# A change to a kernel

A Trainium2 kernel in raw Bass. Each change is traced through the code before it is run; then its result is given, and at the end why.

## The inputs

From the reference program:

~~~python
D_MODEL = 1024
BATCH = 1
SEQ = 1024
DEPTH = 1
PLE_DIM = 256
EPS = 1e-6
GLA_HEADS = 4
GLA_DK = 64
GLA_DV = 128
GLA_RANK = 16
GLA_TAU = 16.0
GLA_CHUNK = 64
GLA_WIDTH = GLA_HEADS * GLA_DV
NSA_HEADS = 8
NSA_KV_HEADS = 2
NSA_GROUP = NSA_HEADS // NSA_KV_HEADS
NSA_DH = 64
NSA_WIDTH = NSA_HEADS * NSA_DH
NSA_KVW = NSA_KV_HEADS * NSA_DH
CMP_LEN = 32
CMP_STRIDE = 16
CMP_HIDDEN = 2 * NSA_DH
SLC_BLOCK = 64
SLC_TOPN = 16
WINDOW = 512
Q_BLOCK = 128
N_BRANCH = 3
ROPE_THETA = 500000.0
ROPE_DIM = NSA_DH // 4
MIX_WIDTH = GLA_WIDTH + NSA_WIDTH
SPLIT_SIZES = [
    GLA_HEADS * GLA_DK,
    GLA_HEADS * GLA_DK,
    GLA_WIDTH,
    GLA_RANK,
    GLA_WIDTH,
    NSA_WIDTH,
    NSA_KVW, NSA_KVW,
    NSA_KVW, NSA_KVW,
    NSA_KVW, NSA_KVW,
    NSA_HEADS * N_BRANCH,
    NSA_WIDTH,
]
IN_WIDTH = int(sum(SPLIT_SIZES))
SPLIT_POINTS = [int(v) for v in np.cumsum(SPLIT_SIZES)[:-1]]
kernel_name = "hymba_gla_nsa_sandwich_ple"
_drawn_inputs = setup_inputs
def setup_inputs(seed: int = 0) -> dict:
    key = jax.random.key(seed)
    ks = jax.random.split(key, 24)
    f32 = jnp.float32
    def nrm(k, shape, scale):
        return jax.random.normal(k, shape, f32) * scale
    def gain(k, shape):
        return 1.0 + 0.01 * jax.random.normal(k, shape, f32)
    L = DEPTH
    return {
        "x": nrm(ks[0], (BATCH, SEQ, D_MODEL), 1.0),
        "p": nrm(ks[1], (DEPTH, BATCH, SEQ, PLE_DIM), 1.0),
        "pre_norm": gain(ks[2], (L, D_MODEL)),
        "w_in": nrm(ks[3], (L, D_MODEL, IN_WIDTH), D_MODEL ** -0.5),
        "gla_a_up": nrm(ks[4], (L, GLA_RANK, GLA_HEADS * GLA_DK), GLA_RANK ** -0.5),
        "gla_a_bias": nrm(ks[5], (L, GLA_HEADS * GLA_DK), 0.1),
        "gla_out_norm": gain(ks[6], (L, GLA_DV)),
        "cmp_pos_k": nrm(ks[7], (L, CMP_LEN, NSA_DH), 0.02),
        "cmp_w1_k": nrm(ks[8], (L, CMP_LEN * NSA_DH, CMP_HIDDEN), (CMP_LEN * NSA_DH) ** -0.5),
        "cmp_w2_k": nrm(ks[9], (L, CMP_HIDDEN, NSA_DH), CMP_HIDDEN ** -0.5),
        "cmp_pos_v": nrm(ks[10], (L, CMP_LEN, NSA_DH), 0.02),
        "cmp_w1_v": nrm(ks[11], (L, CMP_LEN * NSA_DH, CMP_HIDDEN), (CMP_LEN * NSA_DH) ** -0.5),
        "cmp_w2_v": nrm(ks[12], (L, CMP_HIDDEN, NSA_DH), CMP_HIDDEN ** -0.5),
        "w_out": nrm(ks[13], (L, MIX_WIDTH, D_MODEL), MIX_WIDTH ** -0.5),
        "post_norm": gain(ks[14], (L, D_MODEL)),
        "ple_proj": nrm(ks[15], (L, PLE_DIM, D_MODEL), PLE_DIM ** -0.5),
        "ple_gate": nrm(ks[16], (L, D_MODEL, D_MODEL), D_MODEL ** -0.5),
        "ple_norm": gain(ks[17], (L, D_MODEL)),
    }
def setup_inputs(seed=0):
    import zlib
    import numpy as np
    out = dict(_drawn_inputs(seed))
    spreads = {}
    factors = {'pre_norm': 4.432,
     'gla_out_norm': 46.924,
     'cmp_pos_k': 90.107,
     'cmp_pos_v': 157.159,
     'post_norm': 124.55,
     'ple_norm': 200.0,
     'gla_a_bias': 2.776}
    for name, (base, spread) in spreads.items():
        noise = np.random.default_rng([zlib.crc32(name.encode()), seed]).standard_normal(out[name].shape)
        drawn = base * np.exp(spread * noise) if base else spread * noise
        out[name] = __import__('jax').numpy.asarray(drawn.astype(out[name].dtype))
    for name, factor in factors.items():
        out[name] = (out[name] * factor).astype(out[name].dtype)
    return out
~~~

## The kernel

This version passes the check below. Parts that the changes do not touch are left out, as marked.

~~~python
from contextlib import ExitStack
import numpy as np
import concourse.bass as bass
from concourse import mybir
F32 = mybir.dt.float32
F32R = mybir.dt.float32r
BF16 = mybir.dt.bfloat16
U16 = mybir.dt.uint16
# ... lines 9 to 14 stand in the diff
KD = DM // P
EPS = 1e-6
GH, GDK, GDV, RANK = 4, 64, 128, 16
NH, NKV, DH = 8, 2, 64
GRP = NH // NKV
CLEN, CSTR = 32, 16
NCMP = (SEQ - CLEN) // CSTR + 1
CROWS = SEQ // CSTR + NCMP
WINDOW = 512
WT = WINDOW // P + 1
# ... lines 25 to 33 left out
M_WIN, M_CMP = SEQ, SEQ + WT * P
M_END = M_CMP + NCMP + 7 * 8 + 1
def shape_constants():
# ... lines 37 to 53 left out
    low = 0xF14A
# ... lines 55 to 72 left out
def build_program(nc, a):
    chunks = chunk_plan()
    cidx = {c[0]: i for i, c in enumerate(chunks)}
    piece0 = [sum(c[2] for c in chunks[:i]) for i in range(len(chunks) + 1)]
# ... lines 77 to 85 left out
    def sb(name, shape, dt, at):
        return nc.alloc_sbuf_tensor_at(name, shape, dt, offset=at)
# ... lines 88 to 92 left out
    R6 = region(32)
# ... lines 94 to 116 left out
    def sm(name, shape, dt=F32, size=4):
        n = size
        for s in shape[1:]:
            n *= s
        at = small[0]
        small[0] += (n + 31) // 32 * 32
        assert small[0] <= R8 + int(7.9 * 1024)
        return sb(name, shape, dt, at)
    CT = sm("consts", [P, C_END])
    gpre = sm("pre_gain", [P, KD])
    st = sm("stats", [P, 3, 8])
    st2 = sm("stats_gated", [P, 3, 8])
    GT = sm("gates", [P, NT, NH, 3])
    VC = sm("vc_hi_lo", [P, NKV, P], F32R)
    KCN = sm("kc_tok", [P, NKV, DH])
# ... lines 132 to 137 stand in the diff
    HC = sb("cmp_h", [P, 2, P], F32, R6 + 16384)
    HCT = sb("cmp_hT", [P, 2, 128], F32, R6 + 17408)
    SC = sb("cmp_sig", [P, 2, P], F32, R6 + 18432)
    GAU = sb("gla_a_up", [P, 256], F32, R4 + 20480)
    GGN = sb("gla_gain", [P, GDV], F32, R4 + 21504)
    GBI = sb("gla_bias", [P, 2], F32, R4 + 22016)
    GLS = sb("gla_softplus", [P, 2, SEQ], F32, R6)
# ... lines 145 to 159 left out
    QS = sb("qT_hi_lo", [P, NH, SEQ], F32R, R1)
    K1 = sb("kT_hi_hi", [P, 4, SEQ], F32R, R1 + 32768)
    K2 = sb("kT_lo_lo", [P, 4, SEQ], F32R, R1 + 49152)
    PSL = sb("p_slc", [P, 2, GRP, SEQ], F32, R3)
    PWN = sb("p_win", [P, 2, GRP, WT * P], F32, R4)
# ... lines 165 to 172 stand in the diff
    MGh = sb("mix_glaT_hi", [P, 4, SEQ], F32R, R1)
    MGl = sb("mix_glaT_lo", [P, 4, SEQ], F32R, R1 + 16384)
    MNh = sb("mix_nsaT_hi", [P, 4, SEQ], F32R, R6)
    MNl = sb("mix_nsaT_lo", [P, 4, SEQ], F32R, R6 + 16384)
    H = sb("h_tok", [P, NT, DM], F32, R1 + 32768)
# ... lines 178 to 190 left out
    PSUM = ctx.enter_context(nc.psum_tensor("psum", [P, 8, 512], F32))
    def bank(i):
        return PSUM[:, i, :]
    def sem(name):
        return ctx.enter_context(nc.semaphore(name))
# ... lines 196 to 231 left out
    s_mk = sem("masks_in")
# ... lines 233 to 259 left out
    s_gend = sem("gla_end")
    s_qtr = sem("qk_turned")
    s_qhi = sem("qk_hi")
    s_qlo = sem("qk_lo")
    s_qk = sem("scores")
# ... lines 265 to 270 stand in the diff
    s_pt = sem("probs_turned")
    s_phi = sem("pT_hi_made")
    s_plo = sem("pT_lo_made")
    s_pv = sem("pv_done")
    s_ob = sem("o_half_copied")
# ... lines 276 to 317 left out
    def wait_read(eng, c, b):
        eng.wait_ge(s_eva if reader(c, b) == "A" else s_evd, read_count[c, b])
    def wait_chunk_read(eng, c):
        last = {reader(c, b): b for b in range(chunks[c][3])}
        for b in last.values():
            wait_read(eng, c, b)
# ... lines 324 to 332 left out
    def wait_used(eng, i):
        c, k = piece[i]
        if k < final_piece(c):
            eng.wait_ge(s_wused, used_count[i])
        elif k == chunks[c][2] - 1:
            eng.wait_ge(s_bank, bank0[c + 1])
        else:
            eng.wait_ge(s_bank, bank0[c] + 4)
# ... lines 341 to 356 left out
    EARLY = 4
    TRING, ORING = 2, 2
    steps = [(kv, qt, br) for kv in range(NKV) for qt in qorder[kv] for br in range(3)]
    def span(qt, br):
        if br == 0:
            return 0, NCMP
        n = qt + 1 if br == 1 else min(qt + 1, WT)
        return (qt + 1 - n) * P, n * P
    units = []
    first_unit = []
    for s, (kv, qt, br) in enumerate(steps):
# ... lines 368 to 374 stand in the diff
        + [(kind, h, 1) for hs in ((0, 1), (2, 3)) for kind in "qk" for h in (hs if kind == "q" else (hs[0] // 2, hs[0] // 2 + 2))]
    first_half = 9
    stack_bank = [4, 5, 0, 2, 4, 5, 4, 5, 4] + [1, 3] * 4
    gate_bank = {"nzA": (1, 3, 0, 2), "nzB": (1, 3, 6, 7)}
    def buffer_free(s):
        if s < 6:
            return 0
        late = EARLY <= s // 3 < EARLY + 2 and s % 3 == 1
        return first_unit[s - 5 + late]
    def stacks_needed(step):
        kv, qt, br = step
        if qt >= NT // 2:
            return len(stacks)
        last = [("q", 2 * kv + 1, 0), ("c", 0, 0) if br == 0 else ("k", (br - 1) * NKV + kv, 0)]
        return max(stacks.index(x) for x in last) + 1
    def attention_timeline():
        ops, after = {}, {}
# ... lines 392 to 404 left out
        for u, (kind, _, half) in enumerate(stacks):
            before = [v for v in range(u) if stack_bank[v] == stack_bank[u]]
            ops["stack_turn", u] = "P", {"q": 450, "k": 1130, "c": 450}[kind], 0
            after["stack_turn", u] = [("stack_lo", v) for v in before[-1:]] \
                + [("gate_mm", KD - 1), ("gate_mul", u % 2)] * half
            ops["stack_hi", u] = "A", {"q": 1220, "k": 500, "c": 280}[kind], 0
            after["stack_hi", u] = [("stack_turn", u)]
            ops["stack_lo", u] = "V", {"q": 1420, "k": 600, "c": 280}[kind], 0
# ... lines 413 to 436 stand in the diff
            after["low", u] = [("high", u)]
            ops["values", u] = "P", 430, s
            after["values", u] = [("low", u), ("output", j - ORING), ("gate_mul", 3)]
        for j in range(2 * NT):
            ops["half", j] = "A", 600, 3 * j + 2
# ... lines 442 to 449 stand in the diff
        while len(line) < len(ops):
            best = None
            for rank, kind in enumerate(kinds):
                if not queue[kind]:
                    continue
                op = kind, queue[kind][0]
                deps = [d for d in after[op] if d in ops]
                if any(d not in end for d in deps):
                    continue
                eng, dur, s = ops[op]
# ... lines 460 to 464 left out
            eng, dur, _ = ops[op]
# ... lines 466 to 469 left out
    timeline = attention_timeline()
    scaled = {"V": s_normd, "A": s_norma, "P": s_norm}
    def probs(s):
        kv, qt, br = steps[s]
        if br == 2 and s // 3 < EARLY:
            return PSL[:, (s // 3) % 2, :, 512:1024]
        return (PCM, PSL, PWN)[br][:, (s // 3) % 2]
    def spread(copy, b):
        n, half = divmod(b - 2, 2)
        ps, t0 = bank(b), half * 512
        for kv in range(NKV):
# ... lines 481 to 487 left out
    def _(sp):
# ... lines 489 to 527 left out
        for i in range(piece0[1], piece0[cidx["woA"]]):
# ... lines 529 to 533 left out
            if i == piece0[cidx["nzB"]] + 4:
                sp.wait_ge(s_qtr, 4)
                sp.dma_start(MK[:], a["masks"]).then_inc(s_mk, 16)
# ... lines 537 to 557 left out
    def _(pe):
        pe.wait_ge(s_const, 32)
        for half in range(2):
# ... lines 561 to 569 left out
        def project(name, tokens, ready=None, begin=0):
            c = cidx[name]
            _, moving, kt, banks, _ = chunks[c]
            cuts = [(0, 48), (48, 176), (176, 304)] if name == "ag" else \
                [(m * P, (m + 1) * P) for m in range(4)]
            for k in range(kt):
# ... lines 576 to 578 left out
                kk, col = divmod(k, 2) if name in wide else (k, 0)
                first, final = kk == 0, k >= final_piece(c)
                xh, xl = tokens(kk)
                for b in range(4 * col, 4 * col + 4) if name in wide else range(banks):
# ... lines 583 to 588 left out
                    if moving:
                        lo, hi = cuts[b if name in gate_bank else b // 2]
                        ts = slice(0, 512) if name in gate_bank else slice(b % 2 * 512, b % 2 * 512 + 512)
                        ops = ((wh[:, lo:hi], xh[:, ts]), (wh[:, lo:hi], xl[:, ts]), (wl[:, lo:hi], xh[:, ts]))
                        out = bank(gate_bank[name][b] if name in gate_bank else b)[0:hi - lo, :]
                    else:
                        t = place(c, b)[0] if name in wide else b
                        ts = slice(t * P, t * P + P)
                        ops = ((xh[:, ts], wh), (xh[:, ts], wl), (xl[:, ts], wh))
# ... lines 598 to 724 left out
        def gate_piece(k):
# ... lines 726 to 729 left out
            for b in range(4):
                if k == 0 and b < 2:
                    wait_read(pe, cidx["nzA"], b)
                elif k == 0:
                    pe.wait_ge(s_oge, gate_bank["nzB"][b] + 1)
# ... lines 735 to 742 left out
        def stack_turn(u):
            kind, h, half = stacks[u]
            before = [v for v in range(u) if stack_bank[v] == stack_bank[u]]
            if before:
                pe.wait_ge(s_qlo, before[-1] + 1)
            elif half:
                wait_read(pe, cidx["nzB"], u - first_half)
# ... lines 750 to 753 left out
            for i in range(4):
# ... lines 755 to 758 left out
                elif kind == "k":
                    for r in (slice(0, 64), slice(64, 128)):
                        mm = pe.matmul(bank(stack_bank[u])[r, i * P:(i + 1) * P], KSW[:, t, h], ident,
                                       start=True, stop=True)
            if kind == "c":
                for kv in range(NKV):
                    for r in (slice(0, 64), slice(64, 128)):
# ... lines 766 to 790 stand in the diff
            kv, qt, br = steps[s]
            if i == 0:
                for e in sorted(set(scaler[br])):
                    pe.wait_ge(scaled[e], scaled_count(e, s))
            if u >= TRING:
                pe.wait_ge(s_plo, u - TRING + 1)
            else:
                pe.wait_ge(s_qlo, first_half)
# ... lines 799 to 802 left out
            mm.then_inc(s_pt, 1)
        def values(u):
            s, i = units[u]
            kv, qt, br = steps[s]
            first = br == 0
# ... lines 808 to 811 left out
            elif first:
                wait_read(pe, cidx["nzB"], 2 + j)
            pe.wait_ge(s_plo, u + 1)
            n = NCMP if br == 0 else P
            v = VC[0:n, kv] if br == 0 else VS[:, span(qt, br)[0] // P + i, br - 1, kv]
            pe.matmul(bank(6 + j % ORING), v, PTh[0:n, u % 4], start=first, stop=False)
            pe.matmul(bank(6 + j % ORING), v, PTl[0:n, u % 4], start=False, stop=last).then_inc(s_pv, 1)
# ... lines 819 to 824 stand in the diff
                values(n)
            elif kind == "gate_mm":
# ... lines 827 to 833 stand in the diff
            for i in range(4):
                t = 4 * (u % 2) + i
                mm = pe.transpose(bank(u)[:, i * P:(i + 1) * P], GZ[:, t, (u // 2) * P:(u // 2 + 1) * P], ident)
            mm.then_inc(s_mtr, 1)
        def mixed(k):
# ... lines 839 to 860 left out
        def turned_h(group):
            def tokens(k):
                pe.wait_ge(s_hlo, KD * group + k + 1)
# ... lines 864 to 870 left out
        project("ppA", turned_p, lambda b: pe.wait_ge(s_hlo, KD + b + 1))
# ... lines 872 to 886 left out
    def _(act):
        chain = [0]
        def link(ins):
            chain[0] += 1
            ins.then_inc(s_a, 1)
            act.wait_ge(s_a, chain[0])
# ... lines 893 to 903 left out
        for u in range(2 * KD):
# ... lines 905 to 909 left out
            act.activation(XTh[:, k, half * 512:half * 512 + 512], bank(u % 8), ACT.Copy,
                           scale=gpre[:, k:k + 1]).then_inc(s_xhi, 1)
        def read_out(c, banks=None):
            name = chunks[c][0]
            for b in banks or range(chunks[c][3]):
                ps, done = bank(b), bank0[c] + b + 1
                mine = reader(c, b) == "A"
                out = None
                if name in plain and mine:
                    act.wait_ge(s_bank, done)
                    scale = 1.0
                    if name == "gqk":
                        out = GQK[:, b // 2, b % 2 * 512:b % 2 * 512 + 512]
                        scale = GDK ** -0.5 if b < 4 else 1.0
# ... lines 924 to 970 left out
        def decay_exponents(lev):
# ... lines 972 to 974 left out
            act.activation(halves(x, z, False), halves(x, z, False), ACT.Exp, scale=1.0 / 16).then_inc(s_dec_e, 1)
        def decays_from_start():
            act.wait_ge(s_lv, 10)
            act.activation(XB[1][:], GB[:], ACT.Exp, scale=1.0 / 16).then_inc(s_dec_t, 1)
            act.activation(GBL[:], GB[:].rearrange("p c (t j) -> p c t j", j=P)[:, :, :, P - 1], ACT.Exp,
                           scale=1.0 / 16)
        def decays_to_end():
            act.wait_ge(s_ddk, 1)
            act.activation(XB[2][:], XB[2][:], ACT.Exp, scale=1.0 / 16).then_inc(s_dec_t, 1)
# ... lines 984 to 1036 left out
        def gate_sigmoid(b):
# ... lines 1038 to 1043 left out
            act.activation(SG[:, b % 2], bank(gate_bank["nzB"][b]), ACT.Sigmoid).then_inc(s_sig, 1)
        def stack_hi(u):
            kind, h, half = stacks[u]
            act.wait_ge(s_qtr, u + 1)
            cols, ps = slice(half * 512, half * 512 + 512), bank(stack_bank[u])
# ... lines 1049 to 1051 left out
            elif kind == "k":
                ins = act.activation(K1[:, h, cols], ps, ACT.Copy)
            else:
                ins = act.activation(KC1[:, :, 0:NCMP], ps[:, 0:P].rearrange("p (c j) -> p c j", c=2)[:, :, 0:NCMP],
                                     ACT.Copy)
            ins.then_inc(s_qhi, 1)
        def exponent(n):
# ... lines 1059 to 1067 stand in the diff
            act.wait_ge(s_pt, u + 1)
            if u >= 4:
                act.wait_ge(s_pv, u - 3)
            act.activation(PTh[0:n, u % 4], bank(4 + u % TRING)[0:n], ACT.Copy).then_inc(s_phi, 1)
        def output_half(j):
# ... lines 1073 to 1076 left out
        def scale_act(n):
            s, g = divmod(n, GRP)
            nk = span(*steps[s][1:])[1]
            act.wait_ge(s_rg, s + 1)
            x = probs(s)[:, g, 0:nk]
            act.activation(x, x, ACT.Copy, scale=RG[:, n:n + 1]).then_inc(s_norma, 1)
# ... lines 1083 to 1088 stand in the diff
                tile_hi(n)
            elif kind == "half":
                output_half(n)
            elif kind == "gate_hi":
                split_hi(piece0[cidx["nzB"]] + n)
            elif kind == "gate_sig":
# ... lines 1095 to 1120 left out
        def turn_h(group):
            for k in range(KD):
                act.wait_ge(s_htr, KD * group + k + 1)
# ... lines 1124 to 1146 left out
    def _(pool):
        def inverse_rms(mean_eps, out, total, n, width, done):
            pool.tensor_scalar(mean_eps, total, 1.0 / n, EPS, ALU.mult, ALU.add).then_inc(s_mean, 1)
# ... lines 1150 to 1155 left out
        for group in range(2):
            ts = slice(4 * group, 4 * group + 4)
            pool.wait_ge(s_a, sum(t < ts.stop for t in SUM_ACT))
            pool.wait_ge(s_ssq_d, sum(t < ts.stop for t in SUM_DVE))
            inverse_rms(st[:, 1, ts], st[:, 2, ts], st[:, 0, ts], DM, 4, s_rms)
        def split_lo(i):
            c, k = piece[i]
            w = chunks[c][4]
            pool.wait_ge(s_whi, i + 1)
            pool.tensor_tensor(w_lo(i)[:, 0:w], raw[:, i % RAW, 0:w],
                               w_hi(i)[:, 0:w].bitcast(F32), ALU.subtract).then_inc(s_wlo, 1)
        def decay_keys(lev):
            z, x = LEVELS[lev], XB[lev % 3]
            pool.wait_ge(s_dec_e, lev + 1)
            pool.tensor_tensor(halves(x, z, True), halves(x, z, True), halves(GQK[:, 2:4], z, True),
                               ALU.mult).then_inc(s_dec_x, 1)
        decayed = {("gv", 4): 0, ("gv", 5): 1, ("gv", 6): 2, ("kv3", 4): 3, ("kv3", 5): 4, ("kv3", 6): 5,
                   ("nq", 3): 6}
        for i in range(piece0[cidx["nzB"]] + 2):
            split_lo(i)
            c, k = piece[i]
            if (chunks[c][0], k) in decayed:
                decay_keys(decayed[chunks[c][0], k])
            if chunks[c][0] == "nzA" and k in (5, 7):
                half = (k - 5) // 2
# ... lines 1181 to 1196 stand in the diff
                                                ("pgB", st2, s_ess, 4, s_er)):
                if i == piece0[cidx[name]] + 5:
                    pool.wait_ge(total, n)
                    ts = slice(n - 4, n)
                    inverse_rms(stats[:, 1, ts], stats[:, 2, ts], stats[:, 0, ts], DM, 4, done)
        def last_rms(t):
            ts = slice(4 + t, 5 + t)
            pool.wait_ge(s_tss, t + 1)
            inverse_rms(st2[:, 1, ts], st2[:, 2, ts], st2[:, 0, ts], DM, 1, s_tr)
        def add_last(t, half, cols):
            pool.wait_ge(s_to, t + half + 1)
            pool.wait_ge(s_oh, 16 * 4)
            pool.dma_start(a["out"][0, (4 + t) * P:(5 + t) * P, cols], normed(t)[:, cols],
                           accum_op=ALU.add).then_inc(s_acc, 16)
# ... lines 1211 to 1217 left out
        for half in range(2):
            add_last(3, half, slice(512 * half, 512 * half + 512))
    @block.vector
    def _(dve):
        chain = [0]
        def link(ins):
            chain[0] += 1
            ins.then_inc(s_d, 1)
            dve.wait_ge(s_d, chain[0])
        dve.wait_ge(s_const, 32)
        def sum_squares(n):
# ... lines 1229 to 1232 left out
            dve.tensor_tensor_reduce(GV[:, 0:2].rearrange("p a b -> p (a b)"), XN[:, t], XN[:, t], 1.0, 0.0,
                                     ALU.mult, ALU.add, st[:, 0, t:t + 1]).then_inc(s_ssq_d, 1)
        def scale_x(group):
            dve.wait_ge(s_rms, group + 1)
            for t in range(4 * group, 4 * group + 4):
                dve.wait_ge(s_x[t], 16)
                dve.tensor_scalar(XN[:, t], XN[:, t], st[:, 2, t:t + 1], None, ALU.mult).then_inc(s_xn, 1)
# ... lines 1240 to 1243 left out
        for u in range(2 * KD):
# ... lines 1245 to 1249 left out
            dve.scalar_tensor_tensor(XTl[:, k, cols], bank(u % 8), gpre[:, k:k + 1],
                                     XTh[:, k, cols].bitcast(F32), ALU.mult, ALU.subtract).then_inc(s_xlo, 1)
        def read_out(c):
            name = chunks[c][0]
            for b in range(chunks[c][3]):
                ps, done = bank(b), bank0[c] + b + 1
# ... lines 1256 to 1258 left out
                if name in plain:
                    dve.wait_ge(s_bank, done)
                    if name == "gqk":
                        out = GQK[:, b // 2, b % 2 * 512:b % 2 * 512 + 512]
                        if b < 4:
                            dve.tensor_scalar(out, ps, GDK ** -0.5, None, ALU.mult).then_inc(s_evd, 1)
# ... lines 1265 to 1272 left out
                    dve.tensor_copy(out, ps).then_inc(s_evd, 1)
                elif name == "kv3":
                    dve.wait_ge(s_vhi, b + 1)
                    v = ps.rearrange("p (r w c) -> p r w c", r=2, w=2)[:, :, 1]
                    dve.tensor_tensor(VS[:, b, :, :, DH:P], v.rearrange("p r (c d) -> p r c d", c=2),
                                      VS[:, b, :, :, 0:DH].bitcast(F32), ALU.subtract).then_inc(s_evd, 1)
# ... lines 1279 to 1281 left out
                elif name in ("gz", "nzA"):
                    dve.wait_ge(s_sig, b + 1 + (8 if name == "nzA" else 0))
                    out = GZ[:, b] if name == "gz" else NZ[:, b, 0:512]
                    dve.tensor_tensor(out, bank(gate_bank[name][b]) if name in gate_bank else ps, SG[:, b % 2],
                                      ALU.mult).then_inc(s_evd, 1)
# ... lines 1287 to 1369 left out
        for n in range(2):
            ins = dve.tensor_tensor(HC[0:CROWS, n], bank(6 + n)[0:CROWS, 0:P], SC[0:CROWS, n], ALU.mult)
# ... lines 1372 to 1386 left out
        for t in range(NT):
            ins = dve.tensor_tensor(ATT[:, t], ident.unsqueeze(1).to_broadcast([P, GH, P]),
# ... lines 1389 to 1406 left out
        dve.tensor_tensor(XB[2][:].rearrange("p c (t j) -> p (c t) j", j=P),
                          b3[:, :, P - 1:P].to_broadcast([P, 2 * NT, P]), b3, ALU.subtract).then_inc(s_ddk, 1)
# ... lines 1409 to 1412 left out
        dve.tensor_tensor(GQK[:, 0:2], GQK[:, 0:2], XB[1][:], ALU.mult).then_inc(s_qdec, 1)
        dve.wait_ge(s_dec_t, 2)
        dve.wait_ge(s_dec_x, 7)
        dve.tensor_tensor(GQK[:, 2:4], GQK[:, 2:4], XB[2][:], ALU.mult).then_inc(s_kdec, 1)
# ... lines 1417 to 1423 left out
        for t in range(NT - 1):
# ... lines 1425 to 1427 left out
            for ct in range(2):
                for par in range(2):
                    r, cols = slice(64 * par, 64 * par + 64), slice(par * P, (par + 1) * P)
                    new, add = state(t + 1)[r, ct, cols], bank(t)[r, ct * 256 + par * P:ct * 256 + (par + 1) * P]
                    if t == 0:
                        ins = dve.tensor_copy(new, add)
                    else:
                        ins = dve.scalar_tensor_tensor(new, state(t)[r, ct, cols], GBL[r, ct, t:t + 1], add,
# ... lines 1436 to 1440 left out
        for t in range(NT):
            wait_read(dve, cidx["gz"], t)
            z = GZ[:, t].rearrange("p (h d) -> p h d", h=GH)
            dve.tensor_tensor(z, z, GGN[:].unsqueeze(1).to_broadcast([P, GH, GDV]), ALU.mult).then_inc(s_gain, 1)
        def gate_gla(half):
            for t in range(4 * half, 4 * half + 4):
                dve.wait_ge(s_orms, half + 1)
                dve.wait_ge(s_gain, t + 1)
                for h in range(GH):
                    hs = slice(h * P, (h + 1) * P)
                    i = t * GH + h
                    ins = dve.scalar_tensor_tensor(GZ[:, t, hs], GV[:, t, hs], GSS[:, 2, i:i + 1], GZ[:, t, hs],
                                                   ALU.mult, ALU.mult)
                ins.then_inc(s_gend, 1)
# ... lines 1455 to 1457 left out
        def gate_mul(b):
            dve.wait_ge(s_sig, 8 + 4 + b + 1)
            dve.tensor_tensor(NZ[:, b, 512:1024], bank(gate_bank["nzB"][b]), SG[:, b % 2], ALU.mult).then_inc(s_evd, 1)
        def stack_lo(u):
            kind, h, half = stacks[u]
            dve.wait_ge(s_qhi, u + 1)
            cols, ps = slice(half * 512, half * 512 + 512), bank(stack_bank[u])
            if kind == "q":
                for par in range(2):
                    ins = dve.tensor_tensor(QS[64:128, 2 * h + par, cols], ps[64 * par:64 * par + 64],
                                            QS[0:64, 2 * h + par, cols].bitcast(F32), ALU.subtract)
            elif kind == "k":
                ins = dve.tensor_tensor(K2[:, h, cols], ps, K1[:, h, cols].bitcast(F32), ALU.subtract)
            else:
                for kc in (KC1, KC2):
                    dve.memset(kc[:, :, NCMP:NCMP + 1].bitcast(F32), 0.0)
                ins = dve.tensor_tensor(KC2[:, :, 0:NCMP],
# ... lines 1475 to 1504 stand in the diff
            dve.wait_ge(s_rg, s + 1)
            x = probs(s)[:, g, 0:nk]
            dve.tensor_scalar(x, x, RG[:, n:n + 1], None, ALU.mult).then_inc(s_normd, 1)
        def tile_lo(u):
            s, i = units[u]
            n = min(P, span(*steps[s][1:])[1])
            dve.wait_ge(s_phi, u + 1)
            dve.tensor_tensor(PTl[0:n, u % 4], bank(4 + u % TRING)[0:n], PTh[0:n, u % 4].bitcast(F32),
                              ALU.subtract).then_inc(s_plo, 1)
        def output_tile(j):
            kv, qt, _ = steps[3 * j]
# ... lines 1516 to 1518 left out
            for par in range(2):
                ins = dve.tensor_tensor(OT[64 * par:64 * par + 64], o[:, :, par], ob[:, :, par], ALU.add)
            ins.then_inc(s_oev, 1)
            dve.wait_ge(s_oev, j + 1)
            if j == 0:
                wait_read(dve, cidx["nzB"], 3)
            z = NZ[:, 2 * kv:2 * kv + 2, qt * P:(qt + 1) * P]
            dve.tensor_tensor(z, z, OT[:], ALU.mult).then_inc(s_nend, 1)
# ... lines 1527 to 1532 stand in the diff
                scale_dve(n)
            elif kind == "low":
                tile_lo(n)
            elif kind == "output":
                output_tile(n)
            elif kind == "gate_mul":
# ... lines 1539 to 1541 left out
        for u in range(8):
            cols = slice(u % 2 * 512, u % 2 * 512 + 512)
            dve.wait_ge(s_mhi, u + 1)
            dve.tensor_tensor(MGl[:, u // 2, cols], bank(u), MGh[:, u // 2, cols].bitcast(F32),
                              ALU.subtract).then_inc(s_mlo, 1)
        for m in range(4):
            dve.wait_ge(s_nhi, m + 1)
            dve.tensor_tensor(MNl[:, m], NZ[:, m], MNh[:, m].bitcast(F32), ALU.subtract).then_inc(s_nlo, 1)
        def add_normed(x, t, stats, gain, done):
            link(dve.scalar_tensor_tensor(TMP[:, t % 3], x[:, t], stats[:, 2, t:t + 1], gain[:],
                                          ALU.mult, ALU.mult))
            dve.tensor_tensor(H[:, t], H[:, t], TMP[:, t % 3], ALU.add).then_inc(done, 1)
# ... lines 1554 to 1557 left out
        def turn_h(group):
            for k in range(KD):
                cols = slice(group * 512, group * 512 + 512)
                dve.wait_ge(s_hhi, KD * group + k + 1)
                dve.tensor_tensor(HTl[:, k, cols], bank(k), HTh[:, k, cols].bitcast(F32),
                                  ALU.subtract).then_inc(s_hlo, 1)
        read_out(cidx["woA"])
        for u in range(4):
            cols = slice(u % 2 * 512, u % 2 * 512 + 512)
            dve.wait_ge(s_pphi, u + 1)
            dve.tensor_tensor(pTl[:, u // 2, cols], bank(4 + u), pTh[:, u // 2, cols].bitcast(F32),
                              ALU.subtract).then_inc(s_pplo, 1)
# ... lines 1570 to 1580 left out
        def last_e(t, half):
# ... lines 1582 to 1584 left out
            dve.tensor_tensor(g, bank(4 * half + t), g, ALU.mult).then_inc(s_te, 1)
        def last_out(t):
            dve.wait_ge(s_tr, t + 1)
            for half in range(2 if t == 3 else 1):
                cols = slice(512 * half, 512 * half + 512) if t == 3 else slice(0, DM)
                dve.scalar_tensor_tensor(normed(t)[:, cols], GATE[:, 4 + t, cols], st2[:, 2, 4 + t:5 + t],
                                         GPL[:, cols], ALU.mult, ALU.mult).then_inc(s_to, 1)
# ... lines 1592 to 1618 left out
~~~

## The check

Each version is built for the chip and then run in the instruction-level simulator with its race detector on. The run must end, and the outputs must be finite and agree with the reference within bounds. A version can fail by a data race, a semaphore race, a deadlock, NaN or inf, wrong values, a read of memory that it has not written, or a refusal by the build. The simulator fills memory that was never written with NaN and refuses most reads of bytes that still belong to an earlier tile.

## Change 1, to the kernel above

~~~diff
--- before.py
+++ after.py
@@ -9,6 +9,7 @@
 U32 = mybir.dt.uint32
 ALU = mybir.AluOpType
 ACT = mybir.ActivationFunctionType
+FREE = mybir.AxisListType.X
 P = 128
 SEQ, DM = 1024, 1024
 NT = SEQ // P
@@ -132,6 +133,7 @@
     NM = sm("neg_max", [P, 4 * 48])
     SU = sm("exp_sum", [P, 4 * 48])
     RG = sm("gate_over_sum", [P, 4 * 48])
+    CMX = sm("cmp_max", [P, 2, GRP])
     ident = CT[:, C_ID:C_ID + P]
     W2 = sm("cmp_w2", [P, 2, DH])
     PB = sm("cmp_pos", [P, 2, 16])
@@ -165,8 +167,8 @@
     PCM = sb("p_cmp", [P, 2, GRP, 64], F32, R4 + 20480)
     PTh = sb("pT_hi", [P, 4, 512], F32R, R2)
     PTl = sb("pT_lo", [P, 4, 512], F32R, R2 + 8192)
-    KC1 = sb("kcT_hi_hi", [P, NKV, 64], F32R, R6 + 7168)
-    KC2 = sb("kcT_lo_lo", [P, NKV, 64], F32R, R6 + 7680)
+    KC = sb("kcT_hi_lo", [P, NKV, 2, 64], F32R, R6 + 7168)
+    KC1, KC2 = KC[:, :, 0], KC[:, :, 1]
     MK = sb("masks", [P, M_END], U16, R6)
     OB = sb("o_low_half", [64, 512], F32, R6 + 4096)
     OT = sb("o_sum", [P, 2, P], F32, R6 + 6144)
@@ -265,6 +267,14 @@
     s_ttr = sem("scores_masked")
     s_exp = sem("probs")
     s_rg = sem("gate_over_sum")
+    s_rcp = sem("sum_inverted")
+    s_cqk = sem("cmp_scores")
+    s_csum = sem("cmp_scores_summed")
+    s_cmask = sem("cmp_scores_masked")
+    s_cmax = sem("cmp_max_made")
+    s_csub = sem("cmp_max_taken")
+    s_cexp = sem("cmp_probs")
+    s_cadd = sem("cmp_probs_summed")
     s_norm = sem("probs_scaled")
     s_normd = sem("probs_scaled_dve")
     s_norma = sem("probs_scaled_act")
@@ -368,7 +378,25 @@
         first_unit.append(len(units))
         units += [(s, i) for i in range(-(-span(qt, br)[1] // P))]
     first_unit.append(len(units))
-    scaler = ("PPPP", "VPAP", "VPAP")
+    scaler = ("P", "APAP", "VPAP")
+    events, event_of = [], {}
+    for s_, (kv_, qt_, br_) in enumerate(steps):
+        for g_ in range(GRP if br_ else 1):
+            event_of[s_, g_] = len(events)
+            events.append((s_, g_))
+    def masked_count(s, g):
+        return sum(1 for t, h in events[:event_of[s, g] + 1] if steps[t][2])
+    def compressed_count(s):
+        return s // 3 + 1
+    def bank_pair(s, g):
+        return event_of[s, g] % 2 * 2
+    def pair_freed(s, g):
+        return events[event_of[s, g] - 2] if event_of[s, g] >= 2 else None
+    def scores_at(s, g):
+        nk = span(*steps[s][1:])[1]
+        first = 128 if nk == 640 else 0
+        b = bank_pair(s, g)
+        return PSUM[:, b:b + 2].rearrange("p a b -> p (a b)")[:, first:first + nk], 512 - first
     def scaled_count(e, s):
         return sum(scaler[br].count(e) for _, _, br in steps[:s + 1])
     stacks = [("q", h, 0) for h in range(4)] + [("c", 0, 0)] + [("k", h, 0) for h in (0, 2, 1, 3)] \
@@ -413,24 +441,39 @@
             after["stack_lo", u] = [("stack_hi", u)]
         for s, step in enumerate(steps):
             nk = span(*step[1:])[1]
+            freed = pair_freed(s, 0)
+            after_pair = lambda f: [] if f is None else [("mask_max", GRP * f[0] + f[1]) if steps[f[0]][2] else ("csum", f[0])]
+            reuse = ("turn", buffer_free(s) - 1)
+            if step[2] == 0:
+                ops["cscore", s] = "P", 500, s
+                after["cscore", s] = after_pair(freed) + [("stack_lo", stacks_needed(step) - 1)]
+                for kind, eng, dur, *deps in (("csum", "V", 650, ("cscore", s), reuse), ("cmask", "G", 950, ("csum", s)),
+                                              ("cmax", "V", 400, ("cmask", s)), ("csub", "G", 950, ("cmax", s)),
+                                              ("cexp", "A", 550, ("csub", s)), ("gate", "V", 600, ("cexp", s)),
+                                              ("gates", "G", 400, ("gate", s)), ("cscale", "G", 950, ("gates", s))):
+                    ops[kind, s] = eng, dur, s
+                    after[kind, s] = deps
+                continue
             for g in range(GRP):
                 n = GRP * s + g
-                ops["score", n] = "P", 0.83 * nk + 60, s
-                after["score", n] = [("mask_max", n - 2), ("stack_lo", stacks_needed(step) - 1)]
+                ops["score", n] = "P", 0.9 * nk + 60, s
+                after["score", n] = after_pair(pair_freed(s, g)) + [("stack_lo", stacks_needed(step) - 1)]
                 ops["mask_max", n] = "V", 1.04 * nk + 120, s
-                after["mask_max", n] = [("score", n), ("turn", buffer_free(s) - 1)]
+                after["mask_max", n] = [("score", n), reuse]
                 ops["exponent", n] = "A", 0.83 * nk + 250, s
                 after["exponent", n] = [("mask_max", n)]
                 e = scaler[step[2]][g]
-                ops["scale" + e, n] = e if e != "P" else "G", {"V": 0.6, "A": 0.83, "P": 3.6}[e] * nk + 150, s
-                after["scale" + e, n] = [("gate", s)]
-            ops["gate", s] = "V", 250, s
+                ops["scale" + e, n] = e if e != "P" else "G", {"V": 0.6, "A": 0.83, "P": 3.0}[e] * nk + 150, s
+                after["scale" + e, n] = [("gates", s)]
+            ops["gate", s] = "V", 180, s
             after["gate", s] = [("exponent", GRP * s + GRP - 1)]
+            ops["gates", s] = "G", 400, s
+            after["gates", s] = [("gate", s)]
         for u, (s, i) in enumerate(units):
             j = s // 3
             ops["turn", u] = "P", 430, s
-            after["turn", u] = [("scale" + scaler[steps[s][2]][g], GRP * s + g) for g in range(GRP)] \
-                + [("low", u - TRING), ("gate_mm", KD - 1), ("stack_lo", first_half - 1)]
+            after["turn", u] = ([("scale" + scaler[steps[s][2]][g], GRP * s + g) for g in range(GRP)]
+                                if steps[s][2] else [("cscale", s)]) + [("low", u - TRING), ("gate_mm", KD - 1), ("stack_lo", first_half - 1)]
             ops["high", u] = "A", 600, s
             after["high", u] = [("turn", u), ("values", u - 4)]
             ops["low", u] = "V", 720, s
@@ -442,8 +485,8 @@
             after["half", j] = [("values", first_unit[3 * j + 3] - 1), ("output", j - 1)]
             ops["output", j] = "V", 900, 3 * j + 2
             after["output", j] = [("half", j)]
-        kinds = ["values", "half", "output", "low", "high", "turn", "gate", "scaleV", "scaleA", "scaleP",
-                 "exponent", "mask_max", "score", "gate_mul", "gate_sig", "stack_lo", "stack_hi", "stack_turn",
+        kinds = ["values", "half", "output", "low", "high", "turn", "gate", "gates", "cmax", "cexp", "csub", "cmask", "cscale", "scaleV", "scaleA", "scaleP",
+                 "exponent", "csum", "mask_max", "cscore", "score", "gate_mul", "gate_sig", "stack_lo", "stack_hi", "stack_turn",
                  "gate_lo", "gate_hi", "gate_mm"]
         queue = {k: sorted(n for kind, n in ops if kind == k) for k in kinds}
         free, end, line = {"P": 0, "V": 7000, "A": 3000, "G": 0}, {}, []
@@ -766,25 +809,35 @@
                         mm = pe.matmul(bank(stack_bank[u])[r, kv * 64:kv * 64 + NCMP], KCN[0:NCMP, kv],
                                        ident[0:NCMP, 0:NCMP], start=True, stop=True)
             mm.then_inc(s_qtr, 1)
+        def wait_pair(s, g):
+            freed = pair_freed(s, g)
+            if freed and steps[freed[0]][2]:
+                pe.wait_ge(s_ttr, masked_count(*freed))
+            elif freed:
+                pe.wait_ge(s_csum, compressed_count(freed[0]))
+        def compressed_scores(s):
+            kv, qt, _ = steps[s]
+            wait_pair(s, 0)
+            pe.wait_ge(s_qlo, stacks_needed(steps[s]))
+            for g in range(GRP):
+                mm = pe.matmul(bank(bank_pair(s, 0))[:, g * P:(g + 1) * P], QS[:, kv * GRP + g, qt * P:(qt + 1) * P],
+                               KC[:, kv].rearrange("p a j -> p (a j)"), start=True, stop=True)
+            mm.then_inc(s_cqk, 1)
         def scores(n):
             s, g = divmod(n, GRP)
             kv, qt, br = steps[s]
             k0, nk = span(qt, br)
-            if n >= 2:
-                pe.wait_ge(s_ttr, n - 1)
+            wait_pair(s, g)
             if g == 0:
                 pe.wait_ge(s_qlo, stacks_needed(steps[s]))
             lhs = QS[:, kv * GRP + g, qt * P:(qt + 1) * P]
-            for c0 in range(0, nk, 512):
-                w = min(512, nk - c0) if br else NCMP + 1
-                out = bank(n % 2 * 2 + c0 // 512)[:, 0:w]
-                if br == 0:
-                    kk = [KC1[:, kv], KC2[:, kv]]
-                else:
-                    ks = slice(k0 + c0, k0 + c0 + w)
-                    kk = [K1[:, (br - 1) * NKV + kv, ks], K2[:, (br - 1) * NKV + kv, ks]]
-                pe.matmul(out, lhs, kk[0], start=True, stop=False)
-                mm = pe.matmul(out, lhs, kk[1], start=False, stop=True)
+            out, cut = scores_at(s, g)
+            for c0, c1 in ((0, min(cut, nk)), (cut, nk)):
+                if c0 < c1:
+                    ks = slice(k0 + c0, k0 + c1)
+                    h = (br - 1) * NKV + kv
+                    pe.matmul(out[:, c0:c1], lhs, K1[:, h, ks], start=True, stop=False)
+                    mm = pe.matmul(out[:, c0:c1], lhs, K2[:, h, ks], start=False, stop=True)
             mm.then_inc(s_qk, 1)
         def turn(u):
             s, i = units[u]
@@ -819,6 +872,8 @@
         for kind, n in timeline:
             if kind == "score":
                 scores(n)
+            elif kind == "cscore":
+                compressed_scores(n)
             elif kind == "turn":
                 turn(n)
             elif kind == "values":
@@ -827,7 +882,7 @@
                 gate_piece(n)
             elif kind == "stack_turn":
                 stack_turn(n)
-        pe.wait_ge(s_ttr, GRP * len(steps))
+        pe.wait_ge(s_ttr, masked_count(len(steps) - 1, GRP - 1))
         for u in range(8):
             if u == 6:
                 pe.wait_ge(s_oev, 2 * NT)
@@ -1059,9 +1114,13 @@
             s, g = divmod(n, GRP)
             kv, qt, br = steps[s]
             nk = span(qt, br)[1]
-            act.wait_ge(s_ttr, n + 1)
+            act.wait_ge(s_ttr, masked_count(s, g))
             act.activation(probs(s)[:, g, 0:nk], probs(s)[:, g, 0:nk], ACT.Exp, bias=NM[:, n:n + 1],
                            scale=-1.0, accum_out=SU[:, n:n + 1]).then_inc(s_exp, 1)
+        def compressed_exponent(s):
+            act.wait_ge(s_csub, compressed_count(s))
+            x = probs(s)[:, :, 0:NCMP]
+            act.activation(x, x, ACT.Exp, scale=DH ** -0.5).then_inc(s_cexp, 1)
         def tile_hi(u):
             s, i = units[u]
             n = min(P, span(*steps[s][1:])[1])
@@ -1083,6 +1142,8 @@
         for kind, n in timeline:
             if kind == "exponent":
                 exponent(n)
+            elif kind == "cexp":
+                compressed_exponent(n)
             elif kind == "scaleA":
                 scale_act(n)
             elif kind == "high":
@@ -1181,16 +1242,46 @@
                 pool.wait_ge(s_og, 4 * half + 4)
                 ts = slice(4 * GH * half, 4 * GH * half + 4 * GH)
                 inverse_rms(GSS[:, 1, ts], GSS[:, 2, ts], GSS[:, 0, ts], GDV, 4 * GH, s_orms)
-        for kind, n in timeline:
-            if kind == "gate_lo":
-                split_lo(piece0[cidx["nzB"]] + n)
-            if kind != "scaleP":
-                continue
+        def compressed_mask(s):
+            qt = steps[s][1]
+            x, m0 = probs(s)[:, :, 0:NCMP], M_CMP + 7 * 8 - 8 * qt
+            pool.wait_ge(s_csum, compressed_count(s))
+            pool.tensor_tensor(x, x, MK[:, m0:m0 + NCMP].bitcast(BF16).unsqueeze(1).to_broadcast([P, GRP, NCMP]),
+                               ALU.add).then_inc(s_cmask, 1)
+        def compressed_less_max(s):
+            x = probs(s)[:, :, 0:NCMP]
+            pool.wait_ge(s_cmax, compressed_count(s))
+            pool.tensor_tensor(x, x, CMX[:, (s // 3) % 2].unsqueeze(2).to_broadcast([P, GRP, NCMP]),
+                               ALU.subtract).then_inc(s_csub, 1)
+        def gates(s):
+            kv, qt, br = steps[s]
+            n = slice(GRP * s, GRP * s + GRP)
+            pool.wait_ge(s_rcp, s + 1)
+            pool.tensor_tensor(RG[:, n], RG[:, n], GT[:, qt, kv * GRP:(kv + 1) * GRP, br], ALU.mult).then_inc(s_rg, 1)
+        def compressed_scale(s):
+            x = probs(s)[:, :, 0:NCMP]
+            pool.wait_ge(s_rg, s + 1)
+            pool.tensor_tensor(x, x, RG[:, GRP * s:GRP * s + GRP].unsqueeze(2).to_broadcast([P, GRP, NCMP]),
+                               ALU.mult).then_inc(s_norm, 1)
+        def scale_pool(n):
             s, g = divmod(n, GRP)
             nk = span(*steps[s][1:])[1]
             pool.wait_ge(s_rg, s + 1)
             pool.tensor_scalar(probs(s)[:, g, 0:nk], probs(s)[:, g, 0:nk], RG[:, n:n + 1], None,
                                ALU.mult).then_inc(s_norm, 1)
+        for kind, n in timeline:
+            if kind == "gate_lo":
+                split_lo(piece0[cidx["nzB"]] + n)
+            elif kind == "cmask":
+                compressed_mask(n)
+            elif kind == "csub":
+                compressed_less_max(n)
+            elif kind == "gates":
+                gates(n)
+            elif kind == "cscale":
+                compressed_scale(n)
+            elif kind == "scaleP":
+                scale_pool(n)
         for i in range(piece0[cidx["woA"]], len(piece)):
             split_lo(i)
             for name, stats, total, n, done in (("woB", st, s_hss, 4, s_hr), ("pgA", st, s_hss, 8, s_hr),
@@ -1475,30 +1566,45 @@
                                         ps[:, 0:P].rearrange("p (c j) -> p c j", c=2)[:, :, 0:NCMP],
                                         KC1[:, :, 0:NCMP].bitcast(F32), ALU.subtract)
             ins.then_inc(s_qlo, 1)
+        def ready_buffer(s):
+            if s < 2:
+                dve.wait_ge(s_mk, 16)
+                dve.wait_ge(s_gend, NT)
+            if s == 3 * EARLY:
+                wait_read(dve, cidx["nzB"], 3)
+            if s >= 6:
+                dve.wait_ge(s_pt, buffer_free(s))
+        def compressed_sum(s):
+            ready_buffer(s)
+            dve.wait_ge(s_cqk, compressed_count(s))
+            v = bank(bank_pair(s, 0)).rearrange("p (g a j) -> p g j a", g=GRP, a=2)
+            dve.tensor_reduce(probs(s)[:, :, 0:NCMP], v[:, :, 0:NCMP], FREE, ALU.add).then_inc(s_csum, 1)
+        def compressed_max(s):
+            if s >= 6:
+                dve.wait_ge(s_csub, compressed_count(s) - 2)
+            dve.wait_ge(s_cmask, compressed_count(s))
+            dve.tensor_reduce(CMX[:, (s // 3) % 2], probs(s)[:, :, 0:NCMP], FREE, ALU.max).then_inc(s_cmax, 1)
         def mask_max(n):
             s, g = divmod(n, GRP)
             kv, qt, br = steps[s]
             nk = span(qt, br)[1]
-            m0 = {0: M_CMP + 7 * 8 - 8 * qt, 1: SEQ - nk, 2: M_WIN + WT * P - nk}[br]
-            dve.wait_ge(s_qk, n + 1)
-            if n == 0:
-                dve.wait_ge(s_mk, 16)
-                dve.wait_ge(s_gend, NT)
-            if g == 0 and s == 3 * EARLY:
-                wait_read(dve, cidx["nzB"], 3)
-            if g == 0 and s >= 6:
-                dve.wait_ge(s_pt, buffer_free(s))
-            ps = PSUM[:, n % 2 * 2:n % 2 * 2 + 2].rearrange("p a b -> p (a b)")[:, 0:nk]
-            dve.tensor_tensor_reduce(probs(s)[:, g, 0:nk], ps, MK[:, m0:m0 + nk].bitcast(BF16),
+            m0 = {1: SEQ - nk, 2: M_WIN + WT * P - nk}[br]
+            if g == 0:
+                ready_buffer(s)
+            dve.wait_ge(s_qk, masked_count(s, g))
+            dve.tensor_tensor_reduce(probs(s)[:, g, 0:nk], scores_at(s, g)[0], MK[:, m0:m0 + nk].bitcast(BF16),
                                      -(DH ** -0.5), 3.0e38, ALU.add, ALU.min,
                                      NM[:, n:n + 1]).then_inc(s_ttr, 1)
         def gate_over_sum(s):
             kv, qt, br = steps[s]
             n = slice(GRP * s, GRP * s + GRP)
-            dve.wait_ge(s_exp, GRP * (s + 1))
-            link(dve.reciprocal(RG[:, n], SU[:, n]))
-            dve.tensor_tensor(RG[:, n], RG[:, n], GT[:, qt, kv * GRP:(kv + 1) * GRP, br],
-                              ALU.mult).then_inc(s_rg, 1)
+            if br == 0:
+                dve.wait_ge(s_cexp, compressed_count(s))
+                dve.tensor_reduce(SU[:, n], probs(s)[:, :, 0:NCMP], FREE, ALU.add).then_inc(s_cadd, 1)
+                dve.wait_ge(s_cadd, compressed_count(s))
+            else:
+                dve.wait_ge(s_exp, masked_count(s, GRP - 1))
+            dve.reciprocal(RG[:, n], SU[:, n]).then_inc(s_rcp, 1)
         def scale_dve(n):
             s, g = divmod(n, GRP)
             nk = span(*steps[s][1:])[1]
@@ -1527,6 +1633,10 @@
         for kind, n in timeline:
             if kind == "mask_max":
                 mask_max(n)
+            elif kind == "csum":
+                compressed_sum(n)
+            elif kind == "cmax":
+                compressed_max(n)
             elif kind == "gate":
                 gate_over_sum(n)
             elif kind == "scaleV":
~~~

### Trace

1. Hunks in order.
 - `FREE`. `CMX` [P,2,4] fp32, 32 bytes.
 - `KC` [P,2,2,64] at R6+7168, with `KC1` and `KC2` as views.
 - Eight semaphores.
 - `scaler`, `events`, `bank_pair`, `pair_freed`, `scores_at`.
 - Timeline ops `cscore`, `csum`, `cmask`, `cmax`, `csub`, `cexp`, `gates`, `cscale`, and new `kinds`.
 - PE: `wait_pair`, `compressed_scores`, split score windows, tail wait.
 - ACT: `compressed_exponent`, new `s_ttr` wait.
 - Pool: mask, subtract, gates, scales.
 - DVE: `ready_buffer`, two reductions, changed `mask_max` and `gate_over_sum`.

2. KC layout. 2·2·64·4 = 1024 bytes, R6+7168 to 8192, the same span as the old pair. MK ends at 1784·2 = 3568 bytes. For one kv, `KC[:, kv]` is [P,2,64] contiguous: hi 0..63, lo 64..127. ACT writes hi 0..62, DVE writes lo 0..62, and the memset writes column 63 of both views, so all 128 moving columns are written. `pe.wait_ge(s_qlo, stacks_needed(...))` is at least 5 for step 0 (the c stack has index 4). Closed.

3. Compressed matmuls. Four groups write columns g·128..g·128+127 of one bank, each with start and stop true. The Trainium skill's PSUM page says a first matmul clears the bank's bits, not its data; nothing accumulates afterwards, so four starts are harmless. The operand sums are (qhi+qlo)·khi and (qhi+qlo)·klo. `"p (g a j) -> p g j a"` with j=64, cut to 63 and reduced over a, yields their sum as [P,4,63], matching `probs(s)[:, :, 0:NCMP]`. VectorE has one PSUM input and an SBUF fp32 output. Legal.

4. Bank ring. Events: step 0 is event 0 (bank 0); step 1 is events 1..4 (pairs 2,0,2,0); step 2 is 5..8; step 3 is event 9 (pair 2). Event 2, (1,1), waits `s_csum` ≥ 1. Event 3, (1,2), frees event 1 and waits `s_ttr` ≥ masked_count(1,0) = 1. Event 9 waits for event 7, (2,2): masked count 7. Could `cscore` 3 be issued before score (2,3), event 8? Yes, but event 8 is on pair 0 and event 9 on pair 2. Event 11 needs csum(3), event 10 needs event 8. No bank is overwritten early.

5. Score windows. nk=640: first=128, cut=384, so pieces 384 and 256 fill pair columns 128..511 and 512..767; no bank is crossed. nk=1024: 512+512. nk=128: the second interval is (512,128), skipped. Do banks 1 and 3 collide with the late stacks and nzB? They are touched only for nk>512, so qt≥4, where `stacks_needed` is every stack. Narrow steps stay in banks 0 and 2, last used by stacks 2 and 3, below the minimum of 5. Closed.

6. Counts. Score, mask_max and exponent each run in sorted n, so `masked_count(s,g)` is their ordinal: (1,0) gives 1, (2,3) gives 8, (47,3) gives 128. PE's tail waits for 128. The last compressed bank read, csum(45), is covered by score (46,1), whose freed event is (45,0).

7. Buffer waits. `ready_buffer` for s<2 makes both csum(0) and mask_max(4) wait for masks and `s_gend`, whichever DVE meets first. Pool reads MK only after `s_csum`, behind that wait. Can PWN at step 14 be written before step 12's nzB wait, now that it sits in csum(12)? Score (13,1) waits for csum(12), and mask_max runs in order, so step 14 follows. Mask_max (13,0) may precede csum(12), but it writes PSL, not PWN, and its `s_pt` wait of `first_unit[9]` lies behind value products that themselves waited on nzB. Closed. For s≥6, PCM's previous user s-6 has been turned: `buffer_free(s) = first_unit[s-5]`.

8. The compressed chain on PCM: DVE csum, Pool mask (`s_csum`), DVE max (`s_cmask`), Pool subtract (`s_cmax`), ACT exp (`s_csub`), DVE sum (`s_cexp`), reciprocal (`s_cadd`), Pool gates (`s_rcp`), Pool scale (`s_rg`), PE turn (`s_norm`). Every hop has a wait, the same-engine ones included. CMX reuse: at s=6 `s_csub` ≥ 3-2 = 1, which is step 0's reader. Pool touches SBUF only.

9. Values. 0xF14A as bf16 is about -1e30. For a wholly masked row every sum rounds to the same -1e30, the difference is 0 and exp is 1; the old form gave 1 there too. Otherwise exp(0.125·(x-max)) is at most 1 and the sum at least 1. No inf or NaN.

10. `gates` moves to Pool and `s_rg` with it. `gate`, so `s_rcp`, goes in step order, and `gates` is one sorted queue, so `s_rg` ≥ s+1 names step s. RG has 192 columns for 48 steps, no reuse. Who orders GT before Pool? Its writer is in left-out lines; Pool's wait is on a DVE reciprocal later than DVE's ordering behind ACT's exponents and stacks, so the old DVE reader's ordering carries over.

11. `s_norm` now has two producers in different queues: `cscale` and `scaleP`. Targets: step 0 is 1, step 1 is 3, step 2 is 5, step 3 is 6. If cscale(3) ran ahead of scaleP(11), step 2's turn would pass at 5 too early. Both scaleP(9) and scaleP(11) are ready when gates(2) ends, before gates(3) can run, since `gates` is ordered. Only the selection rule could put gates(3) and cscale(3) between them. That rule is left out; the loop does unpack `s` from `ops[op]`. As each kind offers one op, a tie on `rank` never reaches s, so s probably outranks it, and step 2 then goes first. This remains the weak point.

12. Deadlock. Real waits correspond to timeline edges: cmax(s) on csub(s-6) follows through csum(s), turn and cscale(s-6). The mask DMA waits `s_qtr` ≥ 4, which needs stacks 0..3 in four distinct banks. Pool's cmask(0) comes behind it, while pieces through nzB+1 are split before the timeline. No cycle is seen.

13. Build. CMX adds 32 bytes to the small region; its total cannot be formed from the printed lines. Broadcasts [P,1,63] and [P,4,1] to [P,4,63] match their outputs.

14. Weighing: no certain fault. The riskiest access is PE's turn of a buffer that Pool scales in place, closed by `s_norm` only if Pool's scales keep step order, which the ordered `gates` queue and the use of `s` favour. A race there is the leading alternative; a pass is forecast.

Verdict before the run: it passes the check (chance of passing: 73 in 100).

### Result

The version passed the check. It also gave the right result on a Trainium2 chip.

## Why change 1 passed

A near version deadlocked:

~~~text
DeadlockException: Deadlock detected!
simulate(): machine quiescent with 68 timeline(s) still parked — deadlock:
  core 0 I-340: parked on SemWait { wait: SyncWait { sync_type: semaphore, id: 120, ant_name: Some("w_lo_made"), wait_mode: sem_ge_imm, wait_value: Some(65), wait_reg: None }, receive_overhead_ns: 0 }
  core 0 I-4531: parked on SemWait { wait: SyncWait { sync_type: semaphore, id: 178, ant_name: Some("scores_masked"), wait_mode: sem_ge_imm, wait_value: Some(192), wait_reg: None }, receive_overhead_ns: 29 }
~~~

From that version to this one:

~~~diff
--- before.py
+++ after.py
@@ -883,5 +883,5 @@
             elif kind == "stack_turn":
                 stack_turn(n)
-        pe.wait_ge(s_ttr, GRP * len(steps))
+        pe.wait_ge(s_ttr, masked_count(len(steps) - 1, GRP - 1))
         for u in range(8):
             if u == 6:
~~~

The easiest place to break was the count behind `s_ttr`. `mask_max` raises it once per head, and after this change only steps with `br` nonzero run `mask_max`. There are 2·8·3 = 48 steps. The 16 compressed ones now raise `s_csum` instead, so `s_ttr` ends at 32·4 = 128.

PE's wait before the mixed transposes must not ask for more than that total. `pe.wait_ge(s_ttr, masked_count(len(steps) - 1, GRP - 1))` asks for 128. The near version kept `GRP * len(steps)`, which is 192, and its message shows I-4531 parked on `scores_masked` with `wait_value: Some(192)`. No instruction can supply the other 64. The wait of I-340 on `w_lo_made` for 65 is likely downstream of the stopped PE; the message does not link the two.

The rule comes from the code: a threshold must not exceed the increments that remain. The compressed banks lose nothing by it. Scores (46,0) and (46,1) come before the tail, and (46,1) first waits in `wait_pair` for csum(45), the last compressed read of a bank. The other thresholds were recounted too: `exponent`, `mask_max`, `wait_pair` and `gate_over_sum` use `masked_count`, and the waits on semaphores that only compressed steps raise use `compressed_count`; `s_rcp` and `s_rg` rise once in every step, so their waits ask for `s + 1`.

The trace in hindsight. The forecast was right. Step 6 decided it: it recounted `s_ttr` to 128, matched PE's tail wait to it, and checked that csum(45) is still covered. Step 11 rested on the left-out selection rule for the order of Pool's scales under `s_norm`; its targets 1, 3, 5 and 6 recount correctly. Step 10 rested on a left-out writer and wait for `GT`. Step 13 could not form the small-region total. The build and the passing run settle that total and show no race from `s_norm` or `GT` in this schedule; they do not reveal the hidden rule itself.

To carry over. When a change moves some iterations off a counted instruction, recompute every threshold on its semaphore, including a final wait after the loop, and check that the smaller wait still covers the readers that moved to another semaphore.
